# A change to a kernel

A Trainium2 kernel in raw Bass. Each change is traced through the code before it is run; then its result is given, and at the end why.

## The inputs

From the reference program:

~~~python
D_MODEL = 1024
BATCH = 1
SEQ = 512
DEPTH = 1
D_MIX = D_MODEL
ATTN_HEAD_DIM = 64
ATTN_HEADS = (D_MIX // 2) // ATTN_HEAD_DIM
ATTN_KV_HEADS = 2
ATTN_WIDTH = ATTN_HEADS * ATTN_HEAD_DIM
ATTN_KV_WIDTH = ATTN_KV_HEADS * ATTN_HEAD_DIM
WINDOW = 128
BLOCK = 128
ROPE_THETA = 10000.0
GLA_HEADS = 4
GLA_WIDTH = D_MIX - ATTN_WIDTH
GLA_DV = GLA_WIDTH // GLA_HEADS
GLA_DK = GLA_DV // 2
GLA_QK_WIDTH = GLA_HEADS * GLA_DK
GLA_GATE_RANK = 16
GLA_GATE_TAU = 16.0
GLA_CHUNK = 64
D_FF = 2816
PLE_DIM = 256
EPS = 1e-6
IN_SIZES = (ATTN_WIDTH, ATTN_KV_WIDTH, ATTN_KV_WIDTH,
            GLA_QK_WIDTH, GLA_QK_WIDTH, GLA_WIDTH, GLA_GATE_RANK, GLA_WIDTH)
D_IN = sum(IN_SIZES)
DEPTH_2 = 2
CHUNK = 64
Q_BLOCK = 128
ROPE_THETA_2 = 500000.0
ROPE_FRACTION = 4
NORM_EPS = 1e-6
N_MIXERS = 2
DIFF_HEAD_DIM = 64
DIFF_HEADS = D_MODEL // (2 * DIFF_HEAD_DIM)
DIFF_V_DIM = 2 * DIFF_HEAD_DIM
DSA_HEAD_DIM = 64
DSA_HEADS = D_MODEL // DSA_HEAD_DIM
DSA_Q_RANK = D_MODEL // 4
def setup_inputs(seed=0):
    out = dict(first_inputs(seed))
    for name, value in second_inputs(seed + 1).items():
        if name != "x":
            out[name + "_2"] = value
    return out
def setup_inputs(seed=0):
    import zlib
    import numpy as np
    out = dict(_drawn_inputs(seed))
    spreads = {}
    factors = {'q_norm': 7.131,
     'k_norm': 6.378,
     'attn_sinks': 7.237,
     'gla_b_gate': 2.745,
     'ple_gate_norm': 4.716,
     'norm_mix_2': 2.681,
     'norm_mlp_2': 2.733,
     'diff_q_norm_2': 5.074,
     'diff_k_norm_2': 5.011,
     'diff_lam_k1_2': 6.801,
     'diff_subln_2': 4.07,
     'dsa_cq_norm_2': 7.723,
     'dsa_q_norm_2': 8.0,
     'dsa_k_norm_2': 8.0}
    for name, (base, spread) in spreads.items():
        noise = np.random.default_rng([zlib.crc32(name.encode()), seed]).standard_normal(out[name].shape)
        drawn = base * np.exp(spread * noise) if base else spread * noise
        out[name] = __import__('jax').numpy.asarray(drawn.astype(out[name].dtype))
    for name, factor in factors.items():
        out[name] = (out[name] * factor).astype(out[name].dtype)
    return out
~~~

## The kernel

This version passes the check below. Parts that the changes do not touch are left out, as marked.

~~~python
from contextlib import ExitStack
import math
import numpy as np
import concourse.bass as bass
from concourse import mybir
F32 = mybir.dt.float32
F32R = mybir.dt.float32r
BF16 = mybir.dt.bfloat16
I32 = mybir.dt.int32
U8 = mybir.dt.uint8
ALU = mybir.AluOpType
ACT = mybir.ActivationFunctionType
AX = mybir.AxisListType
P = 128
D = 1024
S = 512
KT = D // P
NT = S // P
BC = 256
EPS = 1e-6
BIG = 1e30
HD = 64
# ... lines 23 to 26 left out
TOPK = 128
LAM_INIT = 0.8 - 0.6 * math.exp(0.0)
LEVELS = [64, 32, 16, 8, 4, 2, 1]
# ... lines 30 to 36 stand in the diff
G_ROWS = 87
NORM_GAIN = [G_FFN1, G_MIX, G_FFN2, G_PLEG, G_MIX0, G_MLP0, G_MIX1, G_MLP1]
def constants():
# ... lines 40 to 42 left out
    sel = np.zeros((P, 3, 46), np.float32)
# ... lines 44 to 61 left out
    qi, kj = p[:, None], np.arange(2 * P)[None]
# ... lines 63 to 77 left out
    at, n = {}, 0
# ... lines 79 to 96 left out
def program(nc, io, out):
    at = plan()
    NB = at["end"]
    ctx = ExitStack()
    with ctx:
        def sb(name, shape, dt=F32):
            return ctx.enter_context(nc.sbuf_tensor(name, shape, dt))
        sems = {}
        def sem(name):
            if name not in sems:
                sems[name] = ctx.enter_context(nc.semaphore(name))
            return sems[name]
# ... lines 109 to 115 left out
        KB = KT * S * 4
# ... lines 117 to 124 left out
        xg2_hi, xg2_lo, h2_hi, h2_lo, free_x2, free_h2 = h_hi, h_lo, xg_hi, xg_lo, free_h, free_x
        level = alias("level", [P, 8, P], U8, 2 * KB + 14 * S * 4)
        wgu = alias("wgu", [16, 256], F32, 2 * KB + 15 * S * 4)
        rstd = alias("rstd", [P, S], F32, 4 * KB)
        rstd_tok = sb("rstd_tok", [P, NT])
        buf_a = sb("buf_a", [P, 2, S])
        buf_b = sb("buf_b", [P, 2, S])
        buf_c = sb("buf_c", [P, 2, S])
        buf_d_at = nc.sbuf_base() if callable(nc.sbuf_base) else nc.sbuf_base
        buf_d = sb("buf_d", [P, 2, S])
        ssq = alias("ssq", [P, S], F32, 4 * KB + S * 4)
        sq = alias("sq", [P, 2, S], F32, 4 * KB + 2 * S * 4)
# ... lines 137 to 139 left out
        rs_sq = sb("rs_sq", [P, P])
# ... lines 141 to 148 left out
        gcol = sb("gcol", [P, 8])
        ident = sb("ident", [P, P])
        ident_bf = sb("ident_bf", [P, P], BF16)
        sel = sb("sel", [P, 3, 46])
# ... lines 153 to 155 left out
        mask_bf = sb("mask_bf", [P, 5 * P], BF16)
        mean = sb("mean", [P, P])
# ... lines 158 to 163 stand in the diff
        def use(name, kind, v=0):
            if name in ("a2", "a3"):
                per = {"_oc": KT, "_hi": 0}.get(kind, KT * NT)
                return sem("pairs" + kind), v + (per if name == "a3" else 0)
            users = {"_hi": ("gla", "sub", "cq"), "_rot": ("gq",), "_sin": ("gq",), "_cos": ("gq",),
                     "_out": ("gq", "gla", "sub", "cq")}.get(kind, tuple(TILES))
# ... lines 170 to 176 stand in the diff
            return sem(f"rope_back{r % 2}"), 32 * (r // 2 + 1)
        def rows(w, k0, nk):
            return w[P * k0:P * (k0 + nk), :].rearrange("(k p) f -> p k f", p=P)
        def wait_lo(e, c, j=0):
            e.wait_ge(sem("lo_done"), 2 * j + (c + 1))
        def load(e, c, j, src, nk=KT, cols=BC):
            if c >= 2 or not isinstance(j, int):
                e.wait_ge(sem("lo_done"), 2 * j + (c - 1))
            dst = w_raw[:, c % 2, :].rearrange("p (k f) -> p k f", f=BC)[:, 0:nk, 0:cols]
            e.dma_start(dst, src).then_inc(sem(f"landed{c % 2}"), 16)
# ... lines 187 to 190 left out
        def hi(e, c, j=0):
            if c >= NB:
                return
            e.wait_ge(sem(f"landed{c % 2}"), 16 * j + 16 * (c // 2 + 1))
            if c >= 2:
                e.wait_ge(sem("pe_blk"), 2 * j + (c - 1))
            n = used(c)
            e.activation(w_hi[:, c % 2, 0:n], w_raw[:, c % 2, 0:n], ACT.Copy).then_inc(sem("hi_done"), 1)
        def lo(e, c, j=0):
            if c >= NB:
                return
            e.wait_ge(sem("hi_done"), 2 * j + (c + 1))
            n = used(c)
            e.tensor_tensor(w_lo[:, c % 2, 0:n], w_raw[:, c % 2, 0:n], w_hi[:, c % 2, 0:n].bitcast(F32),
                            ALU.subtract).then_inc(sem("lo_done"), 1)
        def two(c, m):
            return bank[2 * (c % 2) + m]
        def pair_bank(c, t):
            return two(c, t % 2)
# ... lines 210 to 223 left out
        k2 = arena[:, 0:4096].rearrange("p (k t) -> p k t", t=S)
        v2 = arena[:, 4096:8192].rearrange("p (n f) -> p n f", n=NT)
        q2 = free_h2[:, 0:KT, :]
        qi = arena[:, 8192:10240].rearrange("p (k t) -> p k t", t=S)
        ki = arena[:, 10240:10752]
# ... lines 229 to 235 stand in the diff
        cross_of = cross_at.rearrange("p (m h t) i -> p m h (t i)", m=2, h=2)
# ... lines 237 to 255 left out
        first_mask, band_mask, chunk_mask = mask_bf[:, 0:512], mask_bf[:, 256:512], mask_bf[:, 512:640]
# ... lines 257 to 259 left out
        GN = {
            "gq": dict(tiles=[(aq[:, t, :], t, t, gcol[:, 0:1]) for t in range(4)] + [(ak, 4, 4, gains[:, G_KN:G_KN + 1])],
                       pairs=[aq[:, 0:2, :], aq[:, 2:4, :], ak.unsqueeze(1)], sel=0),
            "dq": dict(tiles=[(q2[:, t, :], q2[:, t, :], t, gcol[:, 1:2]) for t in range(KT)], sel=0,
                       pairs=[q2[:, 2 * i:2 * i + 2, :] for i in range(4)]),
            "dk": dict(tiles=[(k2[:, t, :], k2[:, t, :], t, gains[:, G_DK:G_DK + 1]) for t in range(KT)], sel=0,
                       pairs=[k2[:, 2 * i:2 * i + 2, :] for i in range(4)]),
# ... lines 267 to 274 stand in the diff
                        pairs=[q2[:, 2 * i:2 * i + 2, :] for i in range(4)]),
# ... lines 276 to 281 stand in the diff
        def spread_bank(i):
# ... lines 283 to 292 left out
        def _(sp):
# ... lines 294 to 363 left out
                    sp.wait_ge(sem("pe_blk"), at["mix"])
# ... lines 365 to 376 left out
            sp.wait_ge(sem("pe_blk"), at["wout1"] + 1)
# ... lines 378 to 380 left out
            def load_proj():
                c = at["proj"]
                sp.wait_ge(sem("lo_done"), c - 1)
                sp.dma_start(w_raw[:, c % 2, :].rearrange("p (k f) -> p k f", k=2),
                             rows(io["ple_w_proj"][0], 0, 2)).then_inc(sem(f"landed{c % 2}"), 16)
# ... lines 386 to 392 stand in the diff
                    sp.dma_start(buf_a[HD * h:HD * h + HD, r % 2, :],
                                 z[HD * h:HD * h + 16, 4 * i:4 * i + 4, :]).then_inc(packed(r)[0], 16)
            def scatter(r, z, i):
                sp.wait_ge(sem("rope_sum"), r + 1)
                for h in range(2):
                    sp.dma_start(z[HD * h:HD * h + 16, 4 * i:4 * i + 4, :],
                                 buf_b[HD * h:HD * h + HD, r % 2, :]).then_inc(turned_back(r)[0], 16)
# ... lines 400 to 429 left out
            sp.wait_ge(sem("evac"), c + 4)
            for h in range(2):
                sp.dma_start(buf_a[HD * h:HD * h + HD, 0, :], qi[HD * h:HD * h + 16, 0:4, :]).then_inc(packed(PACK["qi"])[0], 16)
# ... lines 433 to 457 stand in the diff
            y = arena[:, 0:4096].rearrange("p (n d) -> p n d", n=NT)
# ... lines 459 to 463 left out
        def _(pe):
            def mm(out, lhsT, rhs, start=True, stop=True):
                return pe.matmul(out, lhsT, rhs, start=start, stop=stop)
# ... lines 467 to 473 left out
                    pe.wait_ge(sem("evac"), 2 * j + (c - 1))
# ... lines 475 to 485 left out
                        last.then_inc(sem("pe_blk"), 1)
# ... lines 487 to 497 left out
                        last.then_inc(sem("pe_blk"), 1)
# ... lines 499 to 513 left out
            def ffn(name, groups, p, gated, between=None, before_down=None):
                for g, tiles in enumerate(groups):
# ... lines 516 to 532 left out
                    if between and g < 2:
                        between(g)
            def gn_stat(name, i):
                d = GN[name]
                pe.wait_ge(*use(name, "_sq", i + 1))
                if i == 0 and use(name, "_rms")[1]:
                    pe.wait_ge(*use(name, "_rms"))
                for j in range(d["pairs"][i].shape[1]):
                    idx = d["tiles"][2 * i + j][2]
                    first, final = 2 * i + j == 0, 2 * i + j == len(d["tiles"]) - 1
# ... lines 543 to 552 left out
                idx = GN[name]["tiles"][i][2]
# ... lines 554 to 565 left out
            def rope_turn(r):
                pe.wait_ge(*packed(r))
                if r:
                    pe.wait_ge(sem("rope_sin"), r)
                mm(bank[5], rot[:], buf_a[:, r % 2, :]).then_inc(sem("rope_rot"), 1)
# ... lines 571 to 604 left out
            pe.wait_ge(sem("evac"), c + 4)
# ... lines 606 to 660 left out
            pe.wait_ge(sem("evac"), c + 10)
# ... lines 662 to 737 left out
            def wout(name, p, waits, first=0):
                for i in range(first, 4):
                    blk(at[name] + i, a=hidden(p), waits=waits if i == 0 else {})
# ... lines 741 to 756 left out
            last.then_inc(sem("pe_blk"), 1)
            wout1_half(1, range(4, KT)).then_inc(sem("pe_blk"), 1)
# ... lines 759 to 816 left out
            tok_blk(c + 8, after=lambda t: gn_stat("dk", 3) if t == 1 else None, a=xg(4))
# ... lines 818 to 843 stand in the diff
                    last.then_inc(use(name, "_s")[0], 1)
                def transposes(u):
                    g, n = units[u]
                    pe.wait_ge(*use(name, "_prob", u + 1))
# ... lines 848 to 853 stand in the diff
                                                    free_x2[:, 2 * (u % 3) + cc, J * P:(J + 1) * P], ident[:])
# ... lines 855 to 861 left out
                def values(u):
                    g, n = units[u]
# ... lines 864 to 869 stand in the diff
                                dst = bank[6 + u // NT % 2][HD * cc:HD * cc + HD, u % NT * P:(u % NT + 1) * P]
                                v = v2[:, J, (2 * g + cc) * HD:(2 * g + cc + 1) * HD]
                            else:
# ... lines 873 to 880 stand in the diff
# ... lines 881 to 884 left out
            pe.wait_ge(sem("evac"), c + 12)
            pe.wait_ge(sem("rope_sin"), 4)
# ... lines 887 to 907 left out
                       ki[hs, 0:(n + 1) * P]).then_inc(sem("dots"), 1)
# ... lines 909 to 913 left out
                        pe.wait_ge(sem("up_copied"), (0 if n_tiles == 4 else 3) + t - 1)
# ... lines 915 to 918 left out
                    last.then_inc(sem("up_mm") if t < n_tiles - 1 else sem("pe_blk"), 1)
# ... lines 920 to 922 left out
                pe.wait_ge(sem("evac"), c + 3)
# ... lines 924 to 926 left out
            def in_k1(k):
# ... lines 928 to 933 left out
                if k == 5:
                    gn_stat("sk", 0)
# ... lines 936 to 971 stand in the diff
            blk(c + 2, a=xg(6), ms=(0,), after=lambda k: gn_step("cq", k - 5) if k in (5, 6) else None)
            up(c + 3, 4, 2 * BC, after=lambda t: gn_stat("kx", 0) if t == 1 else None)
# ... lines 974 to 976 left out
            up(c + 7, KT, 4 * BC, after=in_uq)
# ... lines 978 to 987 stand in the diff
# ... lines 988 to 995 left out
        def _(act):
            def a(out_, in_, f, **kw):
                return act.activation(out_, in_, f, **kw)
# ... lines 999 to 1018 left out
                        act.wait_ge(sem("evac"), 2 * j + (c + 1))
# ... lines 1020 to 1045 left out
                            act.wait_ge(sem("evac"), c + i + 1)
# ... lines 1047 to 1053 left out
            def gn_square(name, i):
                src = GN[name]["pairs"][i]
                if name != "sub" and use(name, "_msq", i)[1]:
                    act.wait_ge(*use(name, "_msq", i))
                a(squares(name, i)[:, 0:src.shape[1], :], src, ACT.Square).then_inc(use(name, "_sq")[0], 1)
            def gn_rms(name):
                act.wait_ge(*use(name, "_msq", len(GN[name]["pairs"])))
                if use(name, "_rs")[1]:
                    act.wait_ge(*use(name, "_rs"))
                a(rs_sq[:], bank[4][:, 0:P], ACT.Sqrt, bias=eps[:]).then_inc(use(name, "_rms")[0], 1)
            def gn_split(name, dst):
                for i, (z, o, idx, g) in enumerate(GN[name]["tiles"]):
# ... lines 1066 to 1105 left out
                    act.wait_ge(sem("evac"), c + i + 1)
# ... lines 1107 to 1156 left out
            act.wait_ge(sem("evac"), at["mix"] + 10)
# ... lines 1158 to 1166 left out
            def wout(name, p):
                c = at[name]
                for i in range(4):
                    act.wait_ge(sem("evac"), c + i + 1)
                    fin(p, 2 * i)
                    fin(p, 2 * i + 1)
                    hi(act, c + 2 + i)
# ... lines 1174 to 1185 left out
                            act.wait_ge(sem("pe_blk"), c + 1)
# ... lines 1187 to 1200 left out
                act.wait_ge(sem("evac"), c + i + 1)
# ... lines 1202 to 1211 left out
                    act.wait_ge(sem("evac"), c + i + 1)
# ... lines 1213 to 1215 left out
            def pairs_attention(name, dsa):
                units = MASK_UNITS if dsa else PAIR_UNITS
                def exp(u):
                    w, so = (units[u][1] + 1) * P, 8 * (u % 4)
                    act.wait_ge(*use(name, "_m", u + 1))
# ... lines 1221 to 1227 stand in the diff
                    w = (units[u][1] + 1) * P
# ... lines 1229 to 1233 left out
                    else:
                        last = a(free_x2[:, 8 + 2 * (u % 2), 0:w], bank[4 + u % 2][:, 0:w], ACT.Copy)
                    last.then_inc(use(name, "_ptc")[0], 1)
# ... lines 1237 to 1243 stand in the diff
                        a(q2[:, g, :], bank[6 + g % 2], ACT.Copy).then_inc(use(name, "_oc")[0], 1)
                        if g % 2:
                            act.wait_ge(*use(name, "_oc", g + 1))
                            gn_square("sub", g // 2)
                exp(0)
                exp(1)
                for u, (g, n) in enumerate(units):
                    ptc(u)
                    if u + 2 < len(units):
# ... lines 1253 to 1261 stand in the diff
            wout("wout2", 5)
# ... lines 1263 to 1265 left out
            def relus(n, heads=range(8)):
                for hh in heads:
                    u, w = 8 * (n - 1) + hh, (n + 1) * P
                    act.wait_ge(sem("dots"), u + 1)
                    if u >= 2:
                        act.wait_ge(sem("dot_acc"), u - 1)
                    a(buf_c[:, u % 2, 0:w], bank[6 + u % 2][:, 0:w], ACT.Relu).then_inc(sem("dot_relu"), 1)
# ... lines 1273 to 1275 left out
                        act.wait_ge(sem("up_mm"), done + t + 1)
                    else:
                        act.wait_ge(sem("pe_blk"), b + 1)
                    a(dst[:, t, :], pair_bank(b, t), ACT.Copy).then_inc(sem("up_copied") if t < n - 1 else sem("evac"), 1)
                    if between:
                        between(t)
            def v_copies(b, f0):
                act.wait_ge(sem("pe_blk"), b + 1)
                for t in range(NT):
                    last = a(v2[:, t, f0:f0 + BC], two(b, t // 2)[:, (t % 2) * BC:(t % 2 + 1) * BC], ACT.Copy,
                             scale=rstd_tok[:, t:t + 1])
                last.then_inc(sem("evac"), 1)
            hi(act, c + 2)
            act.wait_ge(sem("evac"), c + 1)
# ... lines 1290 to 1294 left out
            act.wait_ge(sem("evac"), c + 3)
# ... lines 1296 to 1300 left out
            act.wait_ge(sem("evac"), c + 5)
# ... lines 1302 to 1325 stand in the diff
            for u in range(1, 2 * NT, 2):
# ... lines 1327 to 1329 left out
                a(arena[:, n * D + b * S:n * D + b * S + S], bank[4 + u % 4], ACT.Copy).then_inc(sem("y_copied"), 1)
        @block.vector
        def _(dve):
            chain = [0]
            def link(ins):
                chain[0] += 1
                ins.then_inc(sem("dve_chain"), 1)
                dve.wait_ge(sem("dve_chain"), chain[0])
            def tt(o, x, y, op):
                return dve.tensor_tensor(o, x, y, op)
# ... lines 1340 to 1355 left out
                dve.wait_ge(sem("pe_blk"), 2 * j + (c + 1))
                for m in ms:
                    last = tt(dst[:, m, :], two(c, m), rstd[:], ALU.mult)
                last.then_inc(sem("evac"), 1)
            def evac_tok(c, dst, f0):
                dve.wait_ge(sem("pe_blk"), c + 1)
# ... lines 1362 to 1364 left out
                last.then_inc(sem("evac"), 1)
            def residual(c, i, scale, p_next):
                dve.wait_ge(sem("pe_blk"), c + i + 1)
# ... lines 1368 to 1370 left out
                last.then_inc(sem("evac"), 1)
# ... lines 1372 to 1386 left out
                        dve.wait_ge(sem("evac"), 2 * j + (c + 2))
# ... lines 1388 to 1398 left out
                            dve.wait_ge(sem("evac"), 2 * j + (c + s_ + 1))
# ... lines 1400 to 1422 left out
            def gn_rsqrt(name):
                dve.wait_ge(*use(name, "_rms", 1))
                link(dve.reciprocal(rs_sq[:], rs_sq[:]))
                for n in range(NT):
                    last = dve.tensor_copy(rs_wide[0:16, n * P:(n + 1) * P], rs_sq[32 * n:32 * n + 16, :])
                link(last)
                link(dve.tensor_copy(rs_hi[:], rs_wide))
                tt(rs_lo[:], rs_wide, rs_hi[:].bitcast(F32), ALU.subtract).then_inc(use(name, "_rs")[0], 1)
            def gn_scale(name, i):
                z, o, idx, g = GN[name]["tiles"][i]
# ... lines 1433 to 1453 left out
            def rope(r):
                dve.wait_ge(sem("rope_rot"), r + 1)
                if r >= 2:
                    dve.wait_ge(*turned_back(r - 2))
                tt(buf_b[:, r % 2, :], bank[5], sin_t[:], ALU.mult).then_inc(sem("rope_sin"), 1)
                dve.wait_ge(sem("rope_sin"), r + 1)
                dve.wait_ge(sem("rope_cos"), r + 1)
                tt(buf_b[:, r % 2, :], buf_b[:, r % 2, :], buf_a[:, r % 2, :], ALU.add).then_inc(sem("rope_sum"), 1)
# ... lines 1462 to 1464 left out
                tiles = GN[name]["tiles"]
# ... lines 1466 to 1534 left out
            dve.wait_ge(sem("pe_blk"), c + 3)
# ... lines 1536 to 1538 left out
            last.then_inc(sem("evac"), 1)
            lo(dve, c + 4)
            dve.wait_ge(sem("pe_blk"), c + 4)
            tt(glr, two(c + 3, 0)[0:16, :], rstd[0:16, :], ALU.mult).then_inc(sem("evac"), 1)
# ... lines 1543 to 1729 left out
            for i in range(4):
                evac_tok(c + 8 + i, v2, i * BC)
                lo(dve, c + 10 + i)
                for t in (range(4), range(4, 8), (), ())[i]:
# ... lines 1734 to 1746 stand in the diff
                    link(dve.reciprocal(sm[:, so + 4:so + 6], sm[:, so + 2:so + 4]))
                    p0, p1 = (free_x2[:, 2 * (u % 3) + cc, 0:w] for cc in range(2))
                    if dsa:
                        ts(p0, p0, sm[:, so + 4:so + 5], None, ALU.mult)
                        ts(p1, p1, sm[:, so + 5:so + 6], None, ALU.mult).then_inc(use(name, "_prob")[0], 1)
                    else:
# ... lines 1753 to 1756 left out
                            dve.wait_ge(*use(name, "_t", u - 1))
# ... lines 1758 to 1768 stand in the diff
                    if u + 2 < len(units):
                        smax(u + 2)
                    if dsa and u % NT == 1 and u > NT:
                        out_tile(u // NT - 1)
# ... lines 1773 to 1779 stand in the diff
                residual(at["wout2"], i, 1.0, 5)
# ... lines 1781 to 1784 left out
            def index_sum(n, between=None):
                w = (n + 1) * P
                sc = index_score[n][:, 0:w]
                for hh in range(8):
                    u = 8 * (n - 1) + hh
                    dve.wait_ge(sem("dot_relu"), u + 1)
                    if hh == 0:
                        ts(sc, buf_c[:, u % 2, 0:w], widx[:, n, 0:1], None, ALU.mult).then_inc(sem("dot_acc"), 1)
                    else:
                        dve.wait_ge(sem("dot_acc"), u)
                        stt(sc, buf_c[:, u % 2, 0:w], widx[:, n, hh:hh + 1], sc, ALU.mult, ALU.add).then_inc(sem("dot_acc"), 1)
                    if between:
# ... lines 1797 to 1805 stand in the diff
                    dve.match_replace(sc, top8, sc, -3e38).then_inc(sem("taken"), 1)
                    dve.wait_ge(sem("taken"), turn)
            def mask(n):
                ts(kmask[:, n - 1, 0:(n + 1) * P], index_score[n][:, 0:(n + 1) * P], -2e38, -BIG, ALU.is_gt,
                   ALU.mult).then_inc(sem("kmask_done"), 1)
# ... lines 1811 to 1822 left out
            dve.tensor_scalar(widx, bank[7].rearrange("p (n f) -> p n f", f=P)[:, :, HD:HD + 8],
                              (8 ** -0.5) * (HD ** -0.5), None, ALU.mult).then_inc(sem("widx_read"), 1)
            rope(PACK["qi"])
            rope(PACK["kx"])
# ... lines 1827 to 1876 stand in the diff
                residual(at["wout3"], i, 1.0, 7)
# ... lines 1878 to 1922 left out
            pool.wait_ge(sem("pe_blk"), at["mix"] + 10)
# ... lines 1924 to 1948 left out
    arrays, io = {}, {}
# ... lines 1950 to 1952 left out
        io[name] = nc.dram_tensor("in_" + name, a.shape, mybir.dt.from_np(a.dtype), kind="ExternalInput").ap()
# ... lines 1954 to 1957 left out
~~~

## The check

Each version is built for the chip and then run in the instruction-level simulator with its race detector on. The run must end, and the outputs must be finite and agree with the reference within bounds. A version can fail by a data race, a semaphore race, a deadlock, NaN or inf, wrong values, a read of memory that it has not written, or a refusal by the build. The simulator fills memory that was never written with NaN and refuses most reads of bytes that still belong to an earlier tile.

## Change 1, to the kernel above

~~~diff
--- before.py
+++ after.py
@@ -30,7 +30,7 @@
 TWO_PI = 2 * math.pi
 ROUND = 1.5 * 2.0 ** 23
 PAIR_UNITS = [(g, n) for g in range(KT) for n in (3, 1, 2, 0)]
-MASK_UNITS = [(g, n) for n in range(NT) for g in range(KT)]
+MASK_UNITS = [(g, n) for n in range(1, NT) for g in range(KT)]
 G_FFN1, G_MIX, G_FFN2, G_PLEG, G_PLE, G_MIX0, G_MLP0, G_MIX1, G_MLP1 = range(0, 72, 8)
 G_QN, G_KN, G_GLA, G_DQ, G_DK, G_SUB, G_SQ, G_SK, G_CQ, G_BG, G_LQ, G_LK, G_SINK = (
     72, 73, 74, 75, 76, 77, 78, 79, 80, 82, 84, 85, 86)
@@ -158,6 +158,8 @@
         eps = sb("eps", [P, 1])
         one = sb("one", [P, 1])
         sm = sb("sm", [P, 96])
+        rs_q = sb("rs_q", [P, NT, 2 * KT])
+        sm0 = sb("sm0", [P, 6, 8])
         psum = ctx.enter_context(nc.psum_tensor("psum", [P, 8, S], F32))
         bank = [psum[:, i, :] for i in range(8)]
         TILES = {"gq": 5, "gla": 4, "dq": 8, "dk": 8, "sub": 8, "cq": 2, "kx": 1, "sk": 8, "sq": 8}
@@ -170,7 +172,7 @@
             each = {"_rms": lambda n: 1, "_rs": lambda n: 1, "_sq": lambda n: (TILES[n] + 1) // 2,
                     "_msq": lambda n: (TILES[n] + 1) // 2}.get(kind, TILES.get)
             return sem("norm" + kind), v + sum(each(n) for n in users[:users.index(name)])
-        PACK = {"dq": 0, "dk": 2, "qi": 4, "kx": 5, "sk": 6, "sq": 8}
+        PACK = {"dq": 0, "dk": 2, "qi": 4, "kx": 5, "sq": 6, "sk": 8}
         def packed(r):
             return sem(f"rope_in{r % 2}"), 32 * (r // 2 + 1) - (16 if r % 2 and r >= PACK["kx"] else 0)
         def turned_back(r):
@@ -229,7 +231,14 @@
         cq_hi, cq_lo = h2_lo[:, 0:2, :], h2_lo[:, 2:4, :]
         cq = free_h2[:, 0:2, :]
         kw = free_h2[:, 2, :]
-        index_score = [None, free_h2[:, 13, :], free_h2[:, 12, :], free_h2[:, 14, :]]
+        index_score = [None, free_h2[:, 13, :], free_h2[:, 12, :], rstd[:]]
+        p0 = [b[:, :, :] for b in (buf_c, buf_d)]
+        pt0 = [b[:, :, :] for b in (buf_a, buf_b)]
+        sq_sq = v2.rearrange("p n f -> p (n f)").rearrange("p (k t) -> p k t", t=S)
+        def bank0(h):
+            return psum[:, 6 - 2 * h:8 - 2 * h, :]
+        def heads8(v):
+            return v.rearrange("p c (g k) -> p (c g) k", k=P)
         emb_sum, emb_rms, pos_row = sig[:, 0, :], sig[:, 1, :], sig[0:1, 2, :]
         acc_at = free_x[:, 0:4, :].rearrange("p a (t i) -> p (a t) i", i=P)
         cross_at = free_x[:, 4:10, :].rearrange("p a (b i) -> p (a b) i", i=P)
@@ -267,8 +276,8 @@
             "kx": dict(tiles=[(kw, ki, 0, None)], pairs=[kw.unsqueeze(1)], sel=0),
             "sk": dict(tiles=[(k2[:, t, :], k2[:, t, :], t, gains[:, G_SK:G_SK + 1]) for t in range(KT)], sel=0,
                        pairs=[k2[:, 2 * i:2 * i + 2, :] for i in range(4)]),
-            "sq": dict(tiles=[(q2[:, t, :], q2[:, t, :], t, gcol[:, 2:3]) for t in range(KT)], sel=0,
-                       pairs=[q2[:, 2 * i:2 * i + 2, :] for i in range(4)]),
+            "sq": dict(tiles=[(None, None, t, None) for t in range(KT)], sel=0,
+                       pairs=[sq_sq[:, 2 * i:2 * i + 2, :] for i in range(4)]),
             "gla": dict(tiles=[(gla_o[:, t, :], 4 + t, t, None) for t in range(4)], sel=1,
                         pairs=[psum[:, 4 + 2 * i:6 + 2 * i, :] for i in range(2)]),
             "sub": dict(tiles=[(q2[:, t, :], t, t, gcol[:, 3:4]) for t in range(KT)], sel=1,
@@ -276,6 +285,8 @@
             "cq": dict(tiles=[(cq[:, t, :], t, 0, gains[:, G_CQ + t:G_CQ + t + 1]) for t in range(2)], sel=2, pairs=[cq]),
         }
         def squares(name, i):
+            if name == "sq":
+                return GN[name]["pairs"][i]
             return (buf_a, buf_b, buf_c, sq)[i] if name == "sub" else sq
         def scaled(name, i):
             return (buf_a, buf_b)[0 if name == "gq" else i // 2 % 2][:, i % 2, :]
@@ -386,7 +397,10 @@
             ffn("ffn2", GROUPS1, io["ffn2_w_gate"][0], io["ffn2_w_up"][0], io["ffn2_w_down"][0], between=load_proj)
             plain("gate", io["ple_w_gate"][0], 4)
             def gather(r, name, z, i):
-                sp.wait_ge(*use(name, "_nrm", 4 * i + 4))
+                if name == "sq":
+                    sp.wait_ge(*((sem("up_copied"), 7) if i == 0 else (sem("evac"), at["dsa"] + 8)))
+                else:
+                    sp.wait_ge(*use(name, "_nrm", 4 * i + 4))
                 if r >= 2:
                     sp.wait_ge(sem("rope_sum"), r - 1)
                 for h in range(2):
@@ -433,25 +447,28 @@
             sp.wait_ge(*use("kx", "_nrm", 1))
             sp.dma_start(buf_a[0:HD:4, 1, :], ki[0:16, :]).then_inc(packed(PACK["kx"])[0], 16)
             sp.dma_start(ki[HD + 16:P, :], ki[16:HD, :]).then_inc(sem("kswap"), 16)
+            load(sp, c + 6, 0, v[:, :, k0 + 3 * BC:k0 + 4 * BC])
             scatter(PACK["qi"], qi, 0)
-            load(sp, c + 6, 0, v[:, :, k0 + 3 * BC:k0 + 4 * BC])
             sp.wait_ge(sem("rope_sum"), PACK["kx"] + 1)
             for h in range(2):
                 sp.dma_start(ki[HD * h:HD * h + 16, :], buf_b[0:HD:4, 1, :]).then_inc(turned_back(PACK["kx"])[0], 16)
             load2(c + 7, io["dsa_w_uq_2"][0], 4 * BC)
-            for b in range(4):
+            def load_v(b):
                 load(sp, c + 8 + b, 0, v[:, :, v0 + b * BC:v0 + (b + 1) * BC])
-                if b == 2:
-                    gather(PACK["sk"], "sk", k2, 0)
+            load_v(0)
+            load_v(1)
+            gather(PACK["sq"], "sq", q2, 0)
+            load_v(2)
+            gather(PACK["sq"] + 1, "sq", q2, 1)
+            load_v(3)
+            scatter(PACK["sq"], q2, 0)
+            gather(PACK["sk"], "sk", k2, 0)
+            scatter(PACK["sq"] + 1, q2, 1)
             gather(PACK["sk"] + 1, "sk", k2, 1)
             scatter(PACK["sk"], k2, 0)
-            load(sp, c + 12, 0, rows(io["dsa_w_out_2"][0], 0, KT)[:, :, 0:BC])
             scatter(PACK["sk"] + 1, k2, 1)
-            gather(PACK["sq"], "sq", q2, 0)
-            load(sp, c + 13, 0, rows(io["dsa_w_out_2"][0], 0, KT)[:, :, BC:2 * BC])
-            gather(PACK["sq"] + 1, "sq", q2, 1)
-            scatter(PACK["sq"], q2, 0)
-            scatter(PACK["sq"] + 1, q2, 1)
+            for b in range(2):
+                load(sp, c + 12 + b, 0, rows(io["dsa_w_out_2"][0], 0, KT)[:, :, b * BC:(b + 1) * BC])
             plain("wout3", io["dsa_w_out_2"][0], 4, first=2)
             ffn("mlp1", GROUPS2, None, io["mlp_w1_2"][1], io["mlp_w2_2"][1])
             tok_out = out.rearrange("a (n p) d -> p (a n) d", p=P)
@@ -818,26 +835,28 @@
             tok_blk(c + 9, after=lambda t: gn_step("dk", t), a=xg(4))
             tok_blk(c + 10, after=lambda t: gn_step("dk", 4 + t), mid=lambda t: rope_turn(2) if t == 3 else None, a=xg(4))
             tok_blk(c + 11, mid=lambda t: rope_turn(3) if t == 3 else None, a=xg(4))
-            def pairs_attention(name, dsa):
+            def pairs_attention(name, dsa, early=False):
                 units = MASK_UNITS if dsa else PAIR_UNITS
+                def score_bank(u, cc):
+                    return bank[2 * ((u + dsa) % 2) + cc]
                 def scores(u):
                     g, n = units[u]
                     w = (n + 1) * P
                     if u >= 2:
                         pe.wait_ge(*use(name, "_exp", u - 1))
                     if dsa:
-                        if u in (0, 4):
-                            pe.wait_ge(*turned_back(PACK["sq"] + u // 4))
-                        if n and g == 0:
+                        if g == 0:
                             pe.wait_ge(sem("kmask_done"), n)
+                        if u < 2:
+                            pe.wait_ge(sem("evac"), c + 11 + u)
                     elif u in (0, 16):
                         pe.wait_ge(*turned_back(PACK["dk"] + u // 16))
                     for cc in range(2):
                         hs = slice(HD * cc, HD * cc + HD)
-                        mm(bank[2 * (u % 2) + cc][:, 0:w], q2[hs, g, n * P:(n + 1) * P], k2[hs, g, 0:w], True, False)
+                        mm(score_bank(u, cc)[:, 0:w], q2[hs, g, n * P:(n + 1) * P], k2[hs, g, 0:w], True, False)
                     for cc in range(2):
-                        dst = bank[2 * (u % 2) + cc]
-                        if dsa and n:
+                        dst = score_bank(u, cc)
+                        if dsa:
                             last = mm(dst[:, 0:w], ident_bf[:], kmask[:, n - 1, 0:w], False, True)
                         else:
                             last = mm(dst[:, n * P:w], ident_bf[:], chunk_mask, False, True)
@@ -848,6 +867,8 @@
                     if dsa:
                         if u >= 1:
                             pe.wait_ge(*use(name, "_ptc", u))
+                        else:
+                            pe.wait_ge(sem("n0_ptc"), 2)
                         for cc in range(2):
                             for J in range(n + 1):
                                 last = pe.transpose(bank[4 + cc][:, J * P:(J + 1) * P],
@@ -864,6 +885,8 @@
                     pe.wait_ge(*use(name, "_ptc", u + 1))
                     if u % NT == 0 and u >= 2 * NT:
                         pe.wait_ge(*use(name, "_oc", u // NT - 1))
+                    elif dsa and u % NT == 0:
+                        pe.wait_ge(sem("n0_oc"), u // NT + 1)
                     for J in range(n + 1):
                         for cc in range(2 if dsa else 1):
                             if dsa:
@@ -873,8 +896,14 @@
                                 dst, v = bank[6 + g % 2][:, n * P:(n + 1) * P], v2[:, J, g * P:(g + 1) * P]
                             last = mm(dst, v, free_x2[:, 8 + 2 * (u % 2) + cc, J * P:(J + 1) * P], J == 0, J == n)
                     last.then_inc(use(name, "_pv")[0], 1)
-                scores(0)
+                if early:
+                    scores(0)
+                    return
+                if not dsa:
+                    scores(0)
                 scores(1)
+                if dsa:
+                    first_values(1)
                 for u in range(len(units)):
                     if u + 2 < len(units):
                         scores(u + 2)
@@ -936,36 +965,77 @@
                 if k == 6:
                     rope_turn(PACK["kx"])
             def in_k2(k):
-                if k == 1:
-                    gn_stat("sk", 1)
                 if k == 2:
                     pe.wait_ge(sem("widx_read"), 1)
                 if 2 <= k < 6:
                     dots(1, (2 * k - 4, 2 * k - 3))
+                if k == 6:
+                    gn_stat("sk", 1)
             def in_k3(k):
-                if k < 4:
-                    dots(2, (2 * k, 2 * k + 1))
-                if k == 5:
+                if 1 <= k < 5:
+                    dots(2, (2 * k - 2, 2 * k - 1))
+                if k == 6:
                     gn_stat("sk", 2)
             def in_uq(t):
-                if 2 <= t < 6:
-                    dots(3, (2 * t - 4, 2 * t - 3))
-                if t == 6:
+                dots(3, (t,))
+                if t == 3:
                     gn_stat("sk", 3)
+            def first_scores(h):
+                pe.wait_ge(*turned_back(PACK["sk"] + h))
+                if h == 0:
+                    pe.wait_ge(*use("sk", "_nrm", 8))
+                else:
+                    pe.wait_ge(sem("rs_q"), 1)
+                    pe.wait_ge(sem("rope_sin"), PACK["sk"] + 2)
+                for cc in range(2):
+                    mm(bank0(h)[:, cc, :].rearrange("p (g k) -> p g k", k=P), ident_bf[:],
+                       chunk_mask.unsqueeze(1).to_broadcast([P, 4, P]), True, False)
+                for g in range(4):
+                    for cc in range(2):
+                        hs = slice(HD * cc, HD * cc + HD)
+                        last = mm(bank0(h)[:, cc, g * P:(g + 1) * P], q2[hs, 4 * h + g, 0:P], k2[hs, 4 * h + g, 0:P],
+                                  False, g == 3)
+                last.then_inc(sem("n0_s"), 1)
+            def first_transposes(h):
+                pe.wait_ge(sem("n0_prob"), h + 1)
+                for g in range(4):
+                    for cc in range(2):
+                        part = slice(g * P, (g + 1) * P)
+                        last = pe.transpose(bank0(h)[:, cc, part], p0[h][:, cc, part], ident[:])
+                last.then_inc(sem("n0_t"), 1)
+            def first_values(h):
+                pe.wait_ge(sem("n0_ptc"), h + 1)
+                pe.wait_ge(sem("evac"), c + 10 + 2 * h)
+                for g in range(4):
+                    for cc in range(2):
+                        head, part = 2 * (4 * h + g) + cc, slice(g * P, (g + 1) * P)
+                        last = mm(bank[6 + h][HD * cc:HD * cc + HD, part], v2[:, 0, head * HD:(head + 1) * HD],
+                                  pt0[h][:, cc, part])
+                last.then_inc(sem("n0_pv"), 1)
             def in_v(b, i):
                 j = 8 * b + i
-                if j in (2, 4, 6, 8):
-                    gn_step("sk", j - 2)
-                    gn_step("sk", j - 1)
+                if j in (0, 2, 4, 6):
+                    gn_step("sk", j)
+                    gn_step("sk", j + 1)
                 if j in (1, 3, 5, 7):
                     gn_stat("sq", j // 2)
-                if j in (10, 12):
-                    rope_turn(PACK["sk"] + (j - 10) // 2)
-                if j in (14, 16, 18, 20):
-                    gn_step("sq", j - 14)
-                    gn_step("sq", j - 13)
-                if j in (21, 25):
-                    rope_turn(PACK["sq"] + (j - 21) // 4)
+                if j in (1, 3):
+                    rope_turn(PACK["sq"] + j // 2)
+                if j in (7, 9):
+                    rope_turn(PACK["sk"] + (j - 7) // 2)
+                if j == 10:
+                    pe.wait_ge(*use("sq", "_rms", 1))
+                    pe.transpose(bank[4][:, P:2 * P], rs_sq[:], ident[:]).then_inc(sem("rs_t"), 1)
+                if j in (12, 14):
+                    first_scores((j - 12) // 2)
+                if j == 17:
+                    first_transposes(0)
+                if j == 20:
+                    first_values(0)
+                if j == 22:
+                    first_transposes(1)
+                if j == 28:
+                    pairs_attention("a3", True, early=True)
             blk(c, a=xg(6), waits=xg_waits(6))
             stats(6)
             blk(c + 1, a=xg(6), after=lambda k: gn_stat("cq", 0) if k == 6 else None)
@@ -978,10 +1048,8 @@
             for b in range(4):
                 tok_blk(c + 8 + b, a=xg(6), after=lambda t: in_v(b, 2 * t + 1), mid=lambda t: in_v(b, 2 * t))
             pe.wait_ge(sem("evac"), c + 12)
-            pe.wait_ge(*use("sq", "_nrm", 8))
-            pe.wait_ge(sem("rope_sin"), PACK["sq"] + 2)
             pairs_attention("a3", True)
-            wout("wout3", 7, {4 * i: [use("a3", "_oc", 7 + i)] for i in range(2)})
+            wout("wout3", 7, {4 * i: [use("a3", "_oc", 5 + i)] for i in range(2)})
             ffn("mlp1", GROUPS2, 7, False)
             pe.wait_ge(sem("evac"), NB)
             for n in range(NT):
@@ -1221,7 +1289,9 @@
                     if u >= 3:
                         act.wait_ge(*use(name, "_t", u - 2))
                     for cc in range(2):
-                        last = a(free_x2[:, 2 * (u % 3) + cc, 0:w], bank[2 * (u % 2) + cc][:, 0:w], ACT.Exp,
+                        g, n = units[u]
+                        last = a(free_x2[:, 2 * (u % 3) + cc, 0:w], bank[2 * ((u + dsa) % 2) + cc][:, 0:w], ACT.Exp,
+                                 scale=rs_q[:, n, 2 * g + cc:2 * g + cc + 1] if dsa else 1.0,
                                  bias=sm[:, so + cc:so + cc + 1], accum_out=sm[:, so + 2 + cc:so + 3 + cc])
                     last.then_inc(use(name, "_exp")[0], 1)
                 def ptc(u):
@@ -1237,7 +1307,7 @@
                 def out_tile(g):
                     act.wait_ge(*use(name, "_pv", 4 * (g + 1)))
                     if dsa:
-                        n, g0 = g // 2, 4 * (g % 2)
+                        n, g0 = 1 + g // 2, 4 * (g % 2)
                         a(h2_hi[:, g0:g0 + 4, n * P:(n + 1) * P], bank[6 + g % 2].rearrange("p (a q) -> p a q", q=P),
                           ACT.Copy).then_inc(use(name, "_hi")[0], 1)
                     else:
@@ -1253,9 +1323,13 @@
                         exp(u + 2)
                     if u % NT == 1 and u > NT:
                         out_tile(u // NT - 1)
+                    if dsa and u == 0:
+                        first_out(1)
+                    if dsa and u == 3:
+                        hi(act, at["dsa"] + 13)
                 if not dsa:
                     sqrt_table()
-                out_tile(KT - 1)
+                out_tile(len(units) // NT - 1)
             pairs_attention("a2", False)
             gn_rms("sub")
             gn_split("sub", h2_hi)
@@ -1302,24 +1376,60 @@
             gn_square("sk", 1)
             relus(1)
             hi(act, c + 7)
+            relus(2, (0, 1))
             act.wait_ge(sem("evac"), c + 6)
             gn_square("sk", 2)
-            relus(2)
-            hi(act, c + 8)
-            act.wait_ge(sem("evac"), c + 7)
-            gn_square("sk", 3)
-            up_copies(c + 7, KT, q2, 3, between=lambda t: relus(3, (2 * t - 6, 2 * t - 5)) if 3 <= t < 7 else None)
-            gn_rms("sk")
+            relus(2, range(2, 8))
+            def uq_tile(t):
+                if t < KT - 1:
+                    act.wait_ge(sem("up_mm"), 3 + t + 1)
+                else:
+                    act.wait_ge(sem("pe_blk"), c + 8)
+                ins = a(sq_sq[:, t, :], pair_bank(c + 7, t), ACT.Square)
+                if t % 2:
+                    ins.then_inc(use("sq", "_sq")[0], 1)
+                ins = a(q2[:, t, :], pair_bank(c + 7, t), ACT.Copy, scale=gcol[:, 2:3])
+                ins.then_inc(sem("up_copied") if t < KT - 1 else sem("evac"), 1)
+                relus(3, (t,))
+            for t in range(KT):
+                uq_tile(t)
+                if t == 1:
+                    act.wait_ge(sem("evac"), c + 7)
+                    gn_square("sk", 3)
+                if t == 3:
+                    hi(act, c + 8)
+                if t == 5:
+                    gn_rms("sk")
+            def first_exp(h):
+                act.wait_ge(sem("n0_m"), h + 1)
+                for cc in range(2):
+                    for g in range(4):
+                        i, part = 4 * cc + g, slice(g * P, (g + 1) * P)
+                        head = 2 * (4 * h + g) + cc
+                        last = a(p0[h][:, cc, part], bank0(h)[:, cc, part], ACT.Exp, scale=rs_q[:, 0, head:head + 1],
+                                 bias=sm0[:, 3 * h, i:i + 1], accum_out=sm0[:, 3 * h + 1, i:i + 1])
+                last.then_inc(sem("n0_exp"), 1)
+            def first_ptc(h):
+                act.wait_ge(sem("n0_t"), h + 1)
+                a(pt0[h], bank0(h), ACT.Copy).then_inc(sem("n0_ptc"), 1)
+            def first_out(h):
+                act.wait_ge(sem("n0_pv"), h + 1)
+                a(h2_hi[:, 4 * h:4 * h + 4, 0:P], bank[6 + h].rearrange("p (a q) -> p a q", q=P),
+                  ACT.Copy).then_inc(sem("n0_hi"), 1)
             hi(act, c + 9)
-            for i in range(4):
-                act.wait_ge(sem("evac"), c + 8)
-                gn_square("sq", i)
+            gn_rms("sq")
             v_copies(c + 8, 0)
             hi(act, c + 10)
-            gn_rms("sq")
-            for b in range(1, 4):
-                v_copies(c + 8 + b, b * BC)
-                hi(act, c + 10 + b)
+            first_exp(0)
+            v_copies(c + 9, BC)
+            hi(act, c + 11)
+            first_ptc(0)
+            first_exp(1)
+            first_out(0)
+            first_ptc(1)
+            v_copies(c + 10, 2 * BC)
+            hi(act, c + 12)
+            v_copies(c + 11, 3 * BC)
             pairs_attention("a3", True)
             wout("wout3", 7)
             ffn("mlp1", GROUPS2, 7, False, None)
@@ -1734,13 +1844,17 @@
                     gn_scale("dk", t)
                 if i in (1, 2):
                     rope(1 + i)
-            def pairs_attention(name, dsa, between=None):
+            def pairs_attention(name, dsa, between=None, early=False):
                 units = MASK_UNITS if dsa else PAIR_UNITS
                 def smax(u):
-                    w, so = (units[u][1] + 1) * P, 8 * (u % 4)
+                    g, n = units[u]
+                    w, so, b = (n + 1) * P, 8 * (u % 4), 2 * ((u + dsa) % 2)
                     dve.wait_ge(*use(name, "_s", u + 1))
-                    dve.tensor_reduce(sm[:, so:so + 2], psum[:, 2 * (u % 2):2 * (u % 2) + 2, 0:w], AX.X, ALU.max,
-                                      negate=True).then_inc(use(name, "_m")[0], 1)
+                    ins = dve.tensor_reduce(sm[:, so:so + 2], psum[:, b:b + 2, 0:w], AX.X, ALU.max, negate=True)
+                    if dsa:
+                        link(ins)
+                        ins = tt(sm[:, so:so + 2], sm[:, so:so + 2], rs_q[:, n, 2 * g:2 * g + 2], ALU.mult)
+                    ins.then_inc(use(name, "_m")[0], 1)
                 def norm(u):
                     w, so = (units[u][1] + 1) * P, 8 * (u % 4)
                     dve.wait_ge(*use(name, "_exp", u + 1))
@@ -1758,11 +1872,15 @@
                         stt(d, p1, sm[:, so + 5:so + 6], p0, ALU.mult, ALU.add).then_inc(use(name, "_prob")[0], 1)
                 def out_tile(g):
                     dve.wait_ge(*use(name, "_hi", g + 1))
-                    n, g0 = g // 2, 4 * (g % 2)
+                    n, g0 = 1 + g // 2, 4 * (g % 2)
                     part = slice(n * P, (n + 1) * P)
                     tt(h2_lo[:, g0:g0 + 4, part], bank[6 + g % 2].rearrange("p (a q) -> p a q", q=P),
                        h2_hi[:, g0:g0 + 4, part].bitcast(F32), ALU.subtract).then_inc(use(name, "_oc")[0], 1)
-                smax(0)
+                if early:
+                    smax(0)
+                    return
+                if not dsa:
+                    smax(0)
                 smax(1)
                 for u, (g, n) in enumerate(units):
                     norm(u)
@@ -1773,7 +1891,7 @@
                     if between:
                         between(u)
                 if dsa:
-                    out_tile(KT - 1)
+                    out_tile(len(units) // NT - 1)
             pairs_attention("a2", False)
             gn_split("sub", h2_hi, h2_lo)
             for i in range(4):
@@ -1797,9 +1915,11 @@
                         between(hh)
                 dve.wait_ge(sem("dot_acc"), 8 * n)
                 link(tt(sc[:, n * P:], sc[:, n * P:], chunk_mask, ALU.add))
-            def take(n, part):
+            took = {1: 0, 2: 0, 3: 0}
+            def take(n, rounds):
                 sc = index_score[n][:, 0:(n + 1) * P]
-                for j in part:
+                for j in range(took[n], min(took[n] + rounds, TOPK // 8)):
+                    took[n] = j + 1
                     turn = (n - 1) * (TOPK // 8) + j + 1
                     dve.max(top8, sc).then_inc(sem("top8"), 1)
                     dve.wait_ge(sem("top8"), turn)
@@ -1827,50 +1947,85 @@
             evac_scaled(c + 4, k2[:, 2:4, :])
             lo(dve, c + 6)
             index_sum(1)
-            take(1, range(0, 4))
+            take(1, 2)
             evac_scaled(c + 5, k2[:, 4:6, :])
             lo(dve, c + 7)
-            index_sum(2)
-            take(1, range(4, 9))
+            index_sum(2, between=lambda hh: take(1, 1) if hh in (3, 5) else None)
+            take(1, 3)
             evac_scaled(c + 6, k2[:, 6:8, :])
-            lo(dve, c + 8)
-            take(1, range(9, 11))
-            index_sum(3)
-            take(1, range(11, 16))
+            dve.wait_ge(sem("evac"), c + 7)
+            def in_sum3(hh):
+                if hh in (1, 2, 3, 5, 6):
+                    take(1, 1)
+                if hh == 4:
+                    lo(dve, c + 8)
+                if hh == 6:
+                    gn_rsqrt("sk")
+            index_sum(3, between=in_sum3)
+            gn_scale("sk", 0)
+            gn_scale("sk", 1)
+            take(1, 16)
             mask(1)
-            gn_rsqrt("sk")
             lo(dve, c + 9)
-            for i in range(4):
-                if i == 3:
-                    lo(dve, c + 10)
-                gn_scale("sk", 2 * i)
-                gn_scale("sk", 2 * i + 1)
-                take(2, (2 * i, 2 * i + 1))
-            gn_rsqrt("sq")
-            for i in range(2):
-                rope(PACK["sk"] + i)
-                take(2, (8 + 2 * i, 9 + 2 * i))
-            gn_scale("sq", 0)
-            gn_scale("sq", 1)
+            rope(PACK["sq"])
+            gn_scale("sk", 2)
+            gn_scale("sk", 3)
+            rope(PACK["sq"] + 1)
+            gn_scale("sk", 4)
+            gn_scale("sk", 5)
+            take(2, 1)
+            gn_scale("sk", 6)
+            gn_scale("sk", 7)
+            take(2, 1)
+            rope(PACK["sk"])
+            take(2, 1)
+            rope(PACK["sk"] + 1)
+            dve.wait_ge(sem("rs_t"), 1)
+            dve.reciprocal(rs_q[:], bank[4][:, P:2 * P].rearrange("p (n r) -> p n r", r=32)[:, :, 0:16]).then_inc(sem("rs_q"), 1)
+            lo(dve, c + 10)
+            take(2, 1)
+            def first_max(h):
+                dve.wait_ge(sem("n0_s"), h + 1)
+                if h == 0:
+                    dve.wait_ge(sem("rs_q"), 1)
+                m = sm0[:, 3 * h, :]
+                link(dve.tensor_reduce(m, heads8(bank0(h)), AX.X, ALU.max, negate=True))
+                rs = rs_q[:, 0, 8 * h:8 * h + 8].rearrange("p (g c) -> p c g", c=2)
+                m = m.rearrange("p (c g) -> p c g", c=2)
+                tt(m, m, rs, ALU.mult).then_inc(sem("n0_m"), 1)
+            def first_norm(h):
+                dve.wait_ge(sem("n0_exp"), h + 1)
+                r = sm0[:, 3 * h + 2, :]
+                link(dve.reciprocal(r, sm0[:, 3 * h + 1, :]))
+                tt(heads8(p0[h]), heads8(p0[h]), r.unsqueeze(2).to_broadcast([P, 8, P]), ALU.mult).then_inc(sem("n0_prob"), 1)
+            def first_lo(h):
+                dve.wait_ge(sem("n0_hi"), h + 1)
+                tt(h2_lo[:, 4 * h:4 * h + 4, 0:P], bank[6 + h].rearrange("p (a q) -> p a q", q=P),
+                   h2_hi[:, 4 * h:4 * h + 4, 0:P].bitcast(F32), ALU.subtract).then_inc(sem("n0_oc"), 1)
+            first_max(0)
+            take(2, 2)
+            first_norm(0)
+            first_max(1)
+            take(2, 2)
             lo(dve, c + 11)
-            take(2, (12,))
-            for i in (2, 4):
-                gn_scale("sq", i)
-                gn_scale("sq", i + 1)
-                take(2, ((13, 14), (15,))[i // 2 - 1])
+            take(2, 1)
+            first_norm(1)
+            first_lo(0)
+            take(2, 16)
             mask(2)
-            gn_scale("sq", 6)
-            gn_scale("sq", 7)
-            rope(PACK["sq"])
-            take(3, (0,))
             lo(dve, c + 12)
-            rope(PACK["sq"] + 1)
-            take(3, range(1, 7))
-            lo(dve, c + 13)
+            pairs_attention("a3", True, early=True)
+            take(3, 2)
             def top(u):
-                if u <= 8:
-                    take(3, (7 + u,))
-                if u == 8:
+                if u == 0:
+                    dve.wait_ge(sem("kmask_done"), 2)
+                    first_lo(1)
+                if u == 3:
+                    lo(dve, c + 13)
+                elif u <= 13:
+                    take(3, 2 if u == 13 else 1)
+                if u == 13:
+                    take(3, 16)
                     mask(3)
             pairs_attention("a3", True, between=top)
             for i in range(4):
~~~

### Trace

1. The diff hunk by hunk.
 - `MASK_UNITS` starts at n=1, so 24 units.
 - `rs_q` [P,4,16] and `sm0` [P,6,8] are added.
 - `PACK` puts sq at 6 and 7, sk at 8 and 9.
 - `index_score[3]` moves to `rstd`; `p0` is buf_c/buf_d, `pt0` is buf_a/buf_b, `sq_sq` is a view of v2, and `bank0(h)` is banks 6,7 or 4,5.
 - GN "sq" loses its tiles' operands; its squares are `sq_sq`.
 - SP: new wait in `gather`, new order of gathers, scatters and loads.
 - PE: `score_bank` parity, `early`, n0 waits, new `in_k*`, `in_uq`, `first_*`, `in_v`.
 - ACT: `exp` scaled by rs_q, `out_tile` at 1+g//2, `uq_tile`, and new places for `gn_square("sk", 3)`, `gn_rms` and `first_*`.
 - DVE: `smax` multiplied by rs_q, `take` by count, `first_*`, new rope order, `top`.

2. Packing semaphores. For r=7, `packed` gives 32*4-16=112. Increments on rope_in1 are 32 (r=1), 32 (r=3), 16 (r=5), 32 (r=7), which is 112. For r=9 it is 144, also right. The DVE ropes sq, sq+1, sk, sk+1; PE turns 6, 7, 8, 9 at j=1,3,7,9; SP gathers 6, 7, 8, 9. `gather` 8 waits `rope_sum` 7, the sum of r=6, before buf_a[:,0] is rewritten. The orders agree on all three queues.

3. Does SP block on itself? Scatter(6) waits `rope_sum` 7, which needs turn 6 at j=1 and the DVE's first rope, placed after `gn_scale("sk", 0)` and 1. Those need gn_step at j=0. Gather(8) needs `_nrm` 4, from `gn_scale` 2 and 3 after that rope. gn_step 2 and 3 is j=2. No cycle appears.

4. `sq_sq` lies on v2. ACT writes it in `uq_tile`, and `v_copies(c + 8, 0)` overwrites it. Between them stands `gn_rms("sq")`, which waits `use("sq", "_msq", 4)`, so all four statistics have read it. That stat is at j=7, at the end of block c+8. The overwrite is ordered.

5. Now the shared squares counter. `use` names one semaphore, `norm_sq`, for every user and adds a base: the sum over earlier users. For sk let the base be B; sk has 4 increments, so the base for sq is B+4. A count only identifies a writer if all four sk squares increment before any sq square does. Does ACT still keep that order?
 In the old code `gn_square("sk", 3)` stood before `up_copies(c + 7...)`, and the sq squares followed. In the new code ACT runs gn_square sk 0, 1, 2 (count B+3), then the loop:
 t=0: Square into sq_sq[0], no increment, Copy (up_copied 4), relu u=16.
 t=1: Square into sq_sq[1], `if t % 2: ins.then_inc(use("sq", "_sq")[0], 1)`, count B+4; Copy, up_copied 5; relu u=17. Only then comes `gn_square("sk", 3)`, count B+5.
 t=3, 5, 7: B+6, B+7, B+8.

6. The consumer is PE `gn_stat("sk", 3)`, at `if t == 3` in `in_uq`. Its wait is `pe.wait_ge(*use(name, "_sq", i + 1))`, that is B+4. That value is reached by the Square of uq tile 1, which wrote sq_sq, not the `sq` buffer the statistic reads (`squares` returns `sq` for sk). The wait no longer covers the square of k2[6:8].

7. Does another wait on PE before that point cover it? PE tile 3 of `up` waits `up_copied` at 3 + 3 - 1 = 5, incremented by the copy of tile 1, ahead of gn_square sk 3 on ACT. Tile 4 would wait 6, from after it, but gn_stat comes first. `dots(3, (3,))` is u=19 and writes bank 7, last used by u=17; that relu is also inside uq_tile(1), ahead of gn_square. The dots wait itself is left out, but reuse of that bank asks only for relu 17. The block's hi/lo waits precede the tiles. `gn_square` also waits `evac` c+7 and `_msq` 3, which only delay ACT, not PE. The middle lines of `gn_stat` are left out; its printed waits are `_sq` and, at i == 0, `_rms`. No printed edge leads from that ACT write of `sq` to the PE read.

8. What is met? ACT writes `sq` while PE may read it as the moving operand of the statistic. The engines have separate queues and synchronise only through semaphores, as the Trainium skill's architecture page states. This is an SBUF data race. Is it a semaphore race instead? All increments of norm_sq here come from ACT, a strict FIFO, with B+4 always met by the same instruction. The count is deterministic, so the fault is the unordered memory access. If timing happens to favour ACT the values are still right, but the detector looks at order.

9. The sq statistics. `gn_stat("sq", 0)` waits B+5, reached by gn_square sk 3, after sq pair 0. `gn_stat("sq", 1)` waits B+6, reached by the t=3 Square. These remain covered, since the disorder is only one place.

10. `rstd` as index_score[3]: the DVE's last multiply by rstd, `evac_scaled(c + 6...)`, is followed by `dve.wait_ge(sem("evac"), c + 7)` before `index_sum(3)`. Later token copies use rstd_tok. Ordered.

11. `rs_q`: the transpose writes bank[4][:, P:2P] after `_rms` of sq; the reciprocal waits `rs_t`; `first_scores(1)`, which overwrites banks 4 and 5, waits `rs_q` and `rope_sin` 10. The reciprocal reads PSUM with one tensor input, which is legal. Columns 32n+0..15 match the rows that gn_rsqrt copies.

12. pt0 and p0. first_ptc(0) writes buf_a after n0_t 1, which follows n0_prob, hence the DVE after rope 9. first_ptc(1) writes buf_b after first_scores(1) waited `turned_back(9)`. first_exp writes buf_c after n0_m, past index_sum(3). first_values(0) writes bank 6 after n0_ptc 1, the read of banks 6 and 7. first_values(1) writes bank 7. All closed.

13. Parity in pairs_attention: score, smax and exp all use (u+dsa)%2, so unit 0 uses banks 2,3 at j=28, and unit 1 uses banks 0,1 after evac c+12. The wout3 wait of `_oc` 5+i for six groups matches.

14. Weighing: the only fault found is the sk pair 3 statistic, whose wait at B+4 is met by the sq square of uq tile 1, while the write of `sq` follows later on ACT. It holds on every schedule as a missing order, and comes before the later attention stage. The forecast is a data race on `sq` between ACT's Square and PE's statistic matmul. The residual doubt is an unseen edge in the left-out dots or gn_stat lines.

Verdict before the run: it fails with a data race (chance of passing: 12 in 100).

### Result

The version failed with a data race.

~~~text
RaceCondition: Single-core race (core 0)
READ(sq_59) without proper synchronization with prior op WRITE(sq_59) which is Activation instruction #605, but this READ is only synchronized with Activation instructions through #604.
Prior Instruction I-11272 : ACT Activation wait:S[norm_msq]>=22 out=[dt.float32@sq_59_set:[[1024, 128], [1, 1024]]] in=[dt.float32@arena_set+3072:[[10752, 128], [1, 1024]], 0, 1, 0] func=ActivationFunctionType.Square  update:S[norm_sq]++1
Current Instruction I-7457 :  PE Matmult wait:S[norm_sq]>=23 out=[dt.float32@psum_set+2048:[[4096, 32], [1, 128]]] in=[dt.float32@sq_59_set:[[1024, 128], [1, 128]], dt.float32@sel_set+2:[[138, 128], [1, 32]]] start_tensor_calc=False stop_tensor_calc=False tile_size=(128, 32) tile_position=(0, 0) 
~~~

## Trying a fix

Steps 5 and 6 found this. The wait `norm_sq` >= 23 on PE is their B+4, with B = 19; #604 is the Square of uq tile 1, and #605 is `gn_square("sk", 3)`, writing `sq`. The repair is to put that square before tile 1's increment.

~~~diff
--- before.py
+++ after.py
@@ -1394,5 +1394,5 @@
             for t in range(KT):
                 uq_tile(t)
-                if t == 1:
+                if t == 0:
                     act.wait_ge(sem("evac"), c + 7)
                     gn_square("sk", 3)
~~~

The square of sk pair 3 now makes count 23, and the four sq pairs make 24 to 27, as their statistics expect. ACT waits earlier for `evac` c+7 and `norm_msq` 22, but both come from block c+6 and the DVE's `evac_scaled(c + 6, ...)`, which need nothing from the uq loop, so no cycle appears. The remaining risk is a later fault in the first-tile attention, parts of whose surroundings are left out. Chance of passing: 83 in 100.

The patched version passed the check.

By the patched code `norm_sq` 23 now comes from sk's fourth Square, and the check found no race; the patched version was not run on a chip. The patch cures the fault. It gives up only ACT's work on uq tile 1 ahead of the `evac` c+7 and `norm_msq` waits. "#604 is the Square of uq tile 1" is false: that tile's Copy and `relus(3, (t,))` stand between it and #605, so #604 is likely unit 17's relu. Placing the source of `norm_msq` 22 in block c+6 rested on left-out lines.

## Why change 1 failed

The rule comes from the code: `use` gives all users one counter with fixed bases, and a shared count names its writer only if the increments follow the order of the bases. Before the change, ACT issued all sk squares before the sq ones.

A chip could be harmed too: engines synchronise only by semaphores, so stale squares could give a wrong norm.

The trace in hindsight. The forecast was right. Steps 5 and 6 decided it. Step 7 correctly found that PE's `up_copied` wait of 5 does not cover the Square. Its remark on the reuse of bank 7 rested on a left-out dots wait, and the middle of `gn_stat` was unseen too. The message, covering ACT only up to the instruction before the Square, settles both doubts. Step 4's placing of the j=7 statistic also rested on left-out lines, but the `gn_rms` wait is enough there. The patched version passed, so the check found no second fault behind this one.

To carry over. When users share one counting semaphore with fixed bases and a change interleaves their producers on one engine, recount which instruction brings the count to each waited value, and check that the write the waiter reads is by that instruction or is ordered before it, or that another wait covers it.
